# A change to a kernel

A Trainium2 kernel in raw Bass. Each change is traced through the code before it is run; then its result is given, and at the end why.

## The inputs

From the reference program:

~~~python
D_MODEL = 1024
BATCH = 1
SEQ = 256
DEPTH = 2
N_A_LAYERS = DEPTH // 2
N_B_LAYERS = DEPTH - N_A_LAYERS
D_FF = 2816
FFN_HALF = 0.5
SSM_EXPAND = 2
SSM_D_INNER = SSM_EXPAND * D_MODEL
SSM_HEAD_DIM = 64
SSM_HEADS = SSM_D_INNER // SSM_HEAD_DIM
SSM_GROUPS = 4
SSM_STATE = 128
SSM_CONV = 4
SSM_CHUNK = 256
SSM_CONV_DIM = SSM_D_INNER + 2 * SSM_GROUPS * SSM_STATE
SSM_IN_DIM = SSM_D_INNER + SSM_CONV_DIM + SSM_HEADS
ATT_HEAD_DIM = 64
ATT_HEADS = D_MODEL // ATT_HEAD_DIM
ATT_KV_HEADS = ATT_HEADS // 8
ATT_GROUP = ATT_HEADS // ATT_KV_HEADS
ATT_WINDOW = 128
ATT_BLOCK = ATT_WINDOW
REL_BUCKETS = 32
REL_MAX_DIST = ATT_WINDOW
EPS = 1e-6
DEPTH_2 = 1
CHUNK = 64
MLA_HEADS = 8
MLA_Q_RANK = 384
MLA_KV_RANK = 256
MLA_NOPE = 64
MLA_ROPE = 32
MLA_V = 64
MLA_QK = MLA_NOPE + MLA_ROPE
ROPE_THETA = 10000.0
Q_BLOCK = 128
RWKV_HEADS = 8
RWKV_HEAD = 64
RWKV_DIM = RWKV_HEADS * RWKV_HEAD
W_LORA = 64
A_LORA = 64
G_LORA = 128
LN_X_EPS = 64e-5
IN_COLS = MLA_COLS + RWKV_COLS
def setup_inputs(seed=0):
    out = dict(first_inputs(seed))
    for name, value in second_inputs(seed + 1).items():
        if name != "x":
            out[name + "_2"] = value
    return out
def setup_inputs(seed=0):
    import zlib
    import numpy as np
    out = dict(_drawn_inputs(seed))
    spreads = {}
    factors = {'ssm_conv_b': 3.432,
     'kv_norm': 2.757,
     'k_norm': 4.32,
     'attn_norm': 4.977,
     'q_norm': 4.944,
     'sinks': 4.679,
     'g_mix_2': 3.111,
     'g_cq_2': 6.339,
     'g_ckv_2': 3.778,
     'g_qnorm_2': 6.551,
     'g_knorm_2': 5.996,
     'g_attn_out_2': 29.693,
     'w2_2': 3.633,
     'a0_2': 4.321,
     'k_k_2': 25.031,
     'k_a_2': 3.288,
     'ln_x_w_2': 53.821,
     'ln_x_b_2': 56.321,
     'g_ffn_2': 23.89}
    for name, (base, spread) in spreads.items():
        noise = np.random.default_rng([zlib.crc32(name.encode()), seed]).standard_normal(out[name].shape)
        drawn = base * np.exp(spread * noise) if base else spread * noise
        out[name] = __import__('jax').numpy.asarray(drawn.astype(out[name].dtype))
    for name, factor in factors.items():
        out[name] = (out[name] * factor).astype(out[name].dtype)
    return out
~~~

## The kernel

This version passes the check below. Parts that the changes do not touch are left out, as marked.

~~~python
import math
from contextlib import ExitStack
import numpy as np
import concourse.bass as bass
from concourse import mybir
F32 = mybir.dt.float32
F32R = mybir.dt.float32r
BF16 = mybir.dt.bfloat16
I32 = mybir.dt.int32
U32 = mybir.dt.uint32
ALU = mybir.AluOpType
ACT = mybir.ActivationFunctionType
AX = mybir.AxisListType
P = 128
T = 256
TT = T // P
D = 1024
DC = D // P
# ... lines 19 to 24 left out
HD = 64
# ... lines 26 to 28 left out
BUCKETS = 32
# ... lines 30 to 35 left out
CH = T // RC
# ... lines 37 to 39 left out
SLOTS = 4
def layout(items):
    at, out = 0, {}
# ... lines 43 to 56 left out
        at, n = CONSTS[name]
# ... lines 58 to 96 left out
    put("outside", np.tile(np.where(inside, 0, NEG), (P, 1)))
# ... lines 98 to 122 left out
RING_PLAN = {
    **{f"ffn{k}": (FC // 2, [2, 2, 1, 1]) for k in range(4)},
    "ssm": (1, [11, 10, 10, 10]),
    "ssm_out": (GROUPS, [1, 1, 1, 1]),
    "kv": (1, [1, 1, 1, 0]),
    "attn": (4, [1, 1, 0, 0]),
    "attn_out": (2, [1, 1, 1, 1]),
    "rwkv": (1, [4, 4, 3, 3]),
    "mla": (1, [1, 1, 2, 2]),
    "mla_heads": (2, [1, 1, 0, 0]),
    "mix_out": (2, [1, 1, 1, 1]),
    "route": (PH, [1, 1, 1, 1]),
    "gate_u": (1, [(PRE - ROUTE_PRE) // 2, 0, (PRE - ROUTE_PRE) // 2, 0]),
    "peer_v": (PRE // 4, [1, 1, 1, 1]),
# ... lines 137 to 143 stand in the diff
SPLIT_RINGS = SPLIT_STAGES + ("mla", "peer_v", "peer_b") + OUT_RINGS
RING_OF = {"ssm": ("ssm", "ssm_out"), "attn": ("attn", "attn_out"), "mla": ("mla", "mla_heads"), "mix": ("mix_out",),
           "peer": ("route", "gate_u", "peer_v", "peer_b")}
# ... lines 147 to 155 stand in the diff
    split_norms = {norm_no[s]: len([x for x in SPLIT_STAGES if x in stages and norm_no[x] < norm_no[s]]) for s in norm_no}
    ring_order = [r for s in stages for r in RING_OF.get(s, (s,))]
    def use(stage, slot, i=0, nth=0):
        before = sum(RING_PLAN[r][0] * RING_PLAN[r][1][slot] for r in ring_order[:ring_order.index(stage)])
        return before + nth + i * RING_PLAN[stage][1][slot]
    def use_split(stage, slot, i=0, nth=0):
        order = [r for r in ring_order if r in SPLIT_RINGS]
        before = sum(RING_PLAN[r][0] * RING_PLAN[r][1][slot] for r in order[:order.index(stage)])
# ... lines 164 to 166 left out
    def S(name):
        if name not in sems:
            sems[name] = ctx.enter_context(nc.semaphore(name))
        return sems[name]
    def sb(name, shape, dt=F32):
        return ctx.enter_context(nc.sbuf_tensor(name, shape, dt))
    with ctx:
# ... lines 174 to 176 left out
        u_t = sb("u_t", [P, DC, T])
# ... lines 178 to 183 left out
        stat = sb("stat", [P, 16])
        credit = sb("credit", [P, 1])
        arena = sb("arena", [P, 28064])
        bank = [ctx.enter_context(nc.psum_tensor(f"bank{i}", [P, 512], F32)) for i in range(8)]
        ACC = bank[0:4]
        UP = bank[4:6]
        TP = bank[6:8]
        ROT = bank[4:8]
        def C(name, a=0, b=None):
            at, n = CONSTS[name]
            return con[:, at + a:at + (n if b is None else b)]
        def V(name, a=0, b=None):
            at, n = VECS[name]
            return vec[:, at + a:at + (n if b is None else b)]
        def VD(name, start, n=1):
            return vec[:, bass.ds(VECS[name][0] + start, n)]
        def area(at, *shape):
            n = int(np.prod(shape))
            a = arena[:, at:at + n]
            if len(shape) == 2:
                a = a.rearrange("p (a b) -> p a b", a=shape[0])
            if len(shape) == 3:
                a = a.rearrange("p (a b c) -> p a b c", a=shape[0], b=shape[1])
            return a
        def spread(col, n):
            return col.unsqueeze(2).broadcast_to([col.shape[0], col.shape[1], n])
        full = [S(f"slot_full{s}") for s in range(SLOTS)]
        freed = [S(f"slot_freed{s}") for s in range(SLOTS)]
        hi_made = [S(f"hi_made{s}") for s in range(SLOTS)]
        split_read = [S(f"split_read{s}") for s in range(SLOTS)]
        def load(sp, slot, src, stage, i=0, nth=0):
            sp.wait_ge(freed[slot], use(stage, slot, i, nth) + 1)
            sp.dma_start(ring[slot][:, 0:src.shape[-1]], src).then_inc(full[slot], 16)
        def arrived(pe, slot, stage, i=0, nth=0):
            pe.wait_ge(full[slot], (use(stage, slot, i, nth) + 1) * 16)
        def multiplied(eng, slot, stage, i=0, nth=0):
            eng.wait_ge(freed[slot], use(stage, slot, i, nth) + 2)
        def make_hi(act, slot, stage, i, nth=0):
# ... lines 222 to 224 left out
        def make_lo(dve, slot, stage, i, nth=0):
            dve.wait_ge(hi_made[slot], use_split(stage, slot, i, nth) + 1)
            dve.tensor_tensor(w_lo[slot][:, :], ring[slot][:, :], w_hi[slot][:, :].bitcast(F32),
                              ALU.subtract).then_inc(freed[slot], 1)
# ... lines 229 to 234 left out
        def lead_next(dve, before):
            for stage in stages[stages.index(before) + 1:][:1]:
                lead_vector(dve, stage, slice(0, 1))
        def project_first(pe, stage, *products, one_bank=False):
            for n, (out, slot, ring_stage, i, nth) in enumerate(products):
                multiplied(pe, slot, ring_stage, i, nth)
                for c in range(DC):
                    cols = slice(c * P, (c + 1) * P)
                    if c % 4 == 0:
                        pe.wait_ge(S("u_made" if c == 0 else "u_turned"), 2 * norm_no[stage] + 2)
# ... lines 245 to 254 left out
        def split_done(eng, slot, stage, i, nth=0):
# ... lines 256 to 261 left out
        def project_split(pe, out, slot, stage, i, nth=0):
# ... lines 263 to 268 left out
        def close_split(pe, b, slot, stage, i, last=False):
            multiplied(pe, slot, stage, i)
            for q in range(4):
                rows, cols = slice((q // 2) * P, (q // 2 + 1) * P), slice((q % 2) * 512, (q % 2 + 1) * 512)
# ... lines 273 to 277 left out
        def project(pe, out, slot, width=P):
            for c in range(DC):
                mm = pe.matmul(out, ring[slot][:, c * width:(c + 1) * width], u_t[:, c, :],
                               start=(c == 0), stop=(c == DC - 1))
            return mm
# ... lines 283 to 288 left out
        def clear_acc(pe, updates):
            pe.wait_ge(S("h_updated"), 4 * updates + 1)
# ... lines 291 to 318 left out
        def out_vector(dve, stage, src):
# ... lines 320 to 326 left out
            lead_next(dve, stage.removesuffix("_out"))
            update_h(dve, 1.0, upd[stage.removesuffix("_out")], stage)
        def rstd(act, out, src, n, eps):
            act.activation(out, src, ACT.Ln, scale=1.0 / n, bias=eps)
            act.drain()
            return act.activation(out, out, ACT.Exp, scale=-0.5)
# ... lines 333 to 338 stand in the diff
            return rows[:, q // 2, (q % 2) * 512:(q % 2 + 1) * 512]
        def norm_scalar(act, s):
            m, split = norm_no[s], s in SPLIT_STAGES
            act.preload_act_table_set(LOG_AND_EXP)
            act.wait_ge(S("in_loaded"), 32)
            for q in range(4):
                tt = q // 2
                act.wait_ge(S("h_loaded"), 16)
                act.wait_ge(S("h_updated"), max(4 * upd[s] - 2 + q, 1))
                act.activation(half_of(norm_square, q), half_of(h, q), ACT.Square, accum_out=stat[:, q:q + 1])
                act.drain()
                if q % 2 == 0:
                    act.activation(stat[:, 4 + tt:5 + tt], stat[:, q:q + 1], ACT.Identity, scale=1.0 / D,
                                   bias=stat[:, 14:15])
                else:
                    act.activation(stat[:, 8 + tt:9 + tt], stat[:, q:q + 1], ACT.Ln, scale=1.0 / D,
                                   bias=stat[:, 4 + tt:5 + tt])
# ... lines 356 to 366 stand in the diff
                act.wait_ge(S("u_made"), 2 * m + 2)
                for q in range(4):
                    if q % 2:
                        act.wait_ge(S("u_turned"), 2 * m + q // 2 + 1)
                    act.activation(quarter(u_hi, q), quarter(u_t, q), ACT.Copy).then_inc(S("u_t_split"), 1)
        def norm_vector(dve, s):
            m, split = norm_no[s], s in SPLIT_STAGES
            gain = GAIN[s]
            def rows(tt):
                dve.wait_ge(S("norm_root"), 2 * m + tt + 1)
                for q in (2 * tt, 2 * tt + 1):
                    dve.tensor_scalar(half_of(norm_u, q), half_of(h, q), stat[:, 10 + tt:11 + tt], None,
# ... lines 379 to 385 stand in the diff
                    dve.wait_ge(S("u_turned"), 2 * m + q // 2 + 1)
                for c in range(4):
                    ins = dve.scalar_tensor_tensor(quarter(u_lo, q)[:, c, :], TURNED[q][:, c * P:(c + 1) * P],
# ... lines 389 to 396 stand in the diff
                for q in range(4) if split else ():
                    dve.wait_ge(S("u_t_split"), q + 1)
                    dve.tensor_tensor(quarter(u_lo, q), quarter(u_t, q), quarter(u_hi, q).bitcast(F32),
                                      ALU.subtract).then_inc(S("u_split"), 1)
            else:
                turned(0, u_hi)
                rows(1)
                turned(2, u_hi)
                dve.drain()
                for q in (0, 2, 1, 3):
                    lo(q)
        def keep_busy(pe, n):
# ... lines 409 to 424 stand in the diff
        def u_t_ready(eng, s):
            eng.wait_ge(S("u_made"), 2 * norm_no[s] + 2)
            eng.wait_ge(S("u_turned"), 2 * norm_no[s] + 2)
        def u_split_ready(eng, stage, quarters=4):
            eng.wait_ge(S("u_split"), 4 * split_norms[norm_no[stage]] + quarters)
        def update_h(dve, scale, updates, ring_stage, last_slot=3):
            for q in range(4):
                if q < 3:
                    dve.wait_ge(S("acc_done"), 3 * updates + q + 1)
                else:
                    split_done(dve, last_slot, ring_stage, RING_PLAN[ring_stage][0] - 1)
# ... lines 436 to 443 stand in the diff
            return (0, i + 1, b), (1, i + 1, b), (2, i + b, 1 - b)
        def ffn_sync(sp, k):
            def tile(kind, i, b):
                load(sp, ffn_tile(kind, k, i, b)[0], io[("w1", "w3", "w2")[kind]][k, bass.ds(2 * i + b, 1), :, :],
# ... lines 448 to 453 stand in the diff
                        tile(*ahead)
            tile(2, FC // 2 - 1, 1)
        def ffn_tensor(pe, k, updates):
            stage = f"ffn{k}"
# ... lines 458 to 462 left out
            def down(b, i, last=False):
                pe.wait_ge(S("hid_ready"), base + 2 * i + b + 3)
                close_split(pe, b, 2 + b, stage, i, last)
# ... lines 466 to 478 stand in the diff
                split_done(act, *ffn_tile(1, k, i, b))
                act.activation(silu_buf[:, b, :], UP[b][:, 0:T], ACT.Silu).then_inc(S("silu_ready"), 1)
            act.preload_act_table(ACT.Silu)
            for kind in range(2):
                make_hi(act, *ffn_tile(kind, k, 0, 1))
            with act.Fori(0, FC // 2 - 1) as i:
                for b in range(2):
                    silu(b, i)
                    for kind, *at in ffn_next(k, i, b):
                        make_hi(act, *ffn_tile(kind, k, *at))
# ... lines 489 to 494 stand in the diff
            def gate(b, i):
                dve.wait_ge(S("silu_ready"), base + 2 * i + b + 1)
                dve.wait_ge(split_read[2 + b], use_split(stage, 2 + b, i) + 1)
                dve.tensor_tensor(x_hi[:, b, :], silu_buf[:, b, :], UP[b][:, T:2 * T], ALU.mult)
                dve.tensor_tensor(hid_buf[:, b, :], silu_buf[:, b, :], UP[b][:, T:2 * T], ALU.mult)
                dve.drain()
                dve.tensor_tensor(x_lo[:, b, :], hid_buf[:, b, :], x_hi[:, b, :].bitcast(F32),
# ... lines 502 to 507 stand in the diff
                    for kind, *at in ffn_next(k, i, b):
                        make_lo(dve, *ffn_tile(kind, k, *at))
# ... lines 510 to 515 stand in the diff
                "ffn3": "g_ffn3", "rwkv": "g_mix", "peer": "g_peer"}
        SYNC, POOL, SCALAR, VECTOR, TENSOR = {}, {}, {}, {}, {}
        x_pad = area(4096, 6, 260)
        convs = [area(at, 6, T) for at in (5696, 25984)]
        z_act = area(7232, 4, T)
        xdt = area(8256, TT, GI)
# ... lines 522 to 635 left out
        def ssm_scalar(act):
            def evict(G, m):
# ... lines 638 to 640 left out
                if m < 6:
                    act.activation(x_pad[:, m, CONV - 1:CONV - 1 + T], src, ACT.Copy)
                    col = (6 * G + m) * CONV + CONV - 1
                    act.activation(convs[G % 2][:, m, :], src, ACT.Identity, scale=V("conv_w", col, col + 1),
                                   bias=V("conv_b", 6 * G + m, 6 * G + m + 1)).then_inc(S("ssm_evicted"), 1)
# ... lines 646 to 667 left out
            def squares(G):
                act.wait_ge(S("y_gated"), G + 1)
                act.activation(y_sq[:, :, :], y_grp[:, :, :], ACT.Square).then_inc(S("y_squared"), 1)
            def roots(G):
                act.wait_ge(S("y_summed"), G + 1)
                rstd(act, y_root, TP[0][:, 0:T], GI, stat[:, 14:15]).then_inc(S("y_rooted"), 1)
# ... lines 674 to 683 left out
            act.activation(dt_work[H32, 0, :], bank[1][H32, 0:T], ACT.Identity,
                           bias=V("dt_bias")[H32, :]).then_inc(S("ssm_evicted"), 1)
# ... lines 686 to 691 left out
            act.activation(dt_work[H32, 1, :], dt_work[H32, 1, :], ACT.Ln, bias=C("ones", 0, 1)[H32, :]).then_inc(S("dt_log"), 1)
# ... lines 693 to 714 left out
        def ssm_vector(dve):
# ... lines 716 to 727 left out
            def convolve(G, *tiles_of):
                conv = convs[G % 2]
                for tap in range(CONV - 1):
                    for m in tiles_of:
# ... lines 732 to 734 left out
                        ins = dve.scalar_tensor_tensor(conv[:, m, :], x_pad[:, m, tap:tap + T], V("conv_w", col, col + 1),
                                                       conv[:, m, :], ALU.mult, ALU.add)
                        if tap == CONV - 2:
                            ins.then_inc(S("conv_done"), 1)
                    dve.drain()
            def times_dt(G):
                for tt in range(TT):
                    dve.wait_ge(S("x_turned"), 2 * G + tt + 1)
                    dt_of = dt_cols[:, 2 + tt, GHEADS * G:GHEADS * (G + 1)]
                    dve.tensor_tensor(xdt[:, tt, :].rearrange("p (r q) -> p r q", r=GHEADS),
                                      TP[tt][:, :].rearrange("p (r q) -> p r q", r=GHEADS),
                                      spread(dt_of, HD), ALU.mult).then_inc(S("xdt_ready"), 1)
# ... lines 747 to 764 left out
            def normed(G):
                dve.wait_ge(S("y_rooted"), G + 1)
                for k in range(4):
                    at = 4 * G + k
                    ins = dve.scalar_tensor_tensor(y_all[:, at, :], y_grp[:, k, :], V("g_gate", at, at + 1), y_root, ALU.mult,
                                                   ALU.mult)
                ins.then_inc(S("y_normed"), 1)
# ... lines 772 to 775 left out
            dve.wait_ge(S("rest_loaded"), 16)
# ... lines 777 to 787 left out
            dve.tensor_tensor_scan(dt_work[H32, 4, :], dt_work[H32, 3, :], dt_work[H32, 0, :], 0.0, ALU.mult,
                                   ALU.add).then_inc(S("acum_ready"), 1)
# ... lines 790 to 794 left out
            dve.tensor_copy(dt_cols[:, :, :], TP[0][:, 0:P].rearrange("p (a b) -> p a b", a=4)).then_inc(S("dt_cols_ready"), 1)
# ... lines 796 to 842 left out
                if b < 4 * GROUPS - 2:
                    lo(s + b + 2)
            lead_next(dve, "ssm")
# ... lines 846 to 865 stand in the diff
            pool.wait_ge(S("line_moved"), 16)
            pool.dma_start(bias_all[:, :, :], line_dram.unsqueeze(0).broadcast_to([P, 16, 384])).then_inc(S("line_moved"), 16)
# ... lines 868 to 911 stand in the diff
        bias_tile = area(9728, 2, 2, 384)
        prob = area(11264, 2, 2, 384)
        prob_t = area(12800, 2, 2, 384)
# ... lines 915 to 919 left out
        def attn_sync(sp):
            sp.wait_ge(S("bias_stored"), 16)
            sp.wait_ge(S("h_updated"), 4 * upd["attn"] + 1)
            def query(b, i):
                load(sp, b, io["w_q"][bass.ds(2 * i + b, 1), :, :], "attn", i)
            def table(b, i):
                sp.wait_ge(S("scored"), 4 * i + 2 * b + 2)
                for a in range(2):
                    rows = bias_dram[bass.ds(4 * i + 2 * b + a, 1), 127:127 + P * 383].rearrange(
                        "h (q y) -> q (h y)", y=383)
                    sp.dma_start(bias_tile[:, b, a, 0:P], rows[:, P:2 * P]).then_inc(S(f"bias_loaded{b}"), 16)
                    sp.dma_start(bias_tile[:, b, a, P:384], rows[:, 0:2 * P]).then_inc(S(f"bias_loaded{b}"), 16)
# ... lines 932 to 945 left out
        def attn_tensor(pe):
            def queries(b, i, first=False):
# ... lines 948 to 950 left out
                project(pe, Q[b][:, 0:T], b).then_inc(freed[b], 1)
            def query_sums(b, i):
                pe.wait_ge(S("qk_squared"), 2 * i + b + 3)
                pe.matmul(Q[b][:, T:2 * T], C("blk64"), at_sq[:, b, :], start=True, stop=True).then_inc(S("qk_summed"), 1)
# ... lines 955 to 970 left out
            def outputs(b, i):
                pe.wait_ge(S("o_ready"), 2 * i + b + 2)
                for a in range(2):
# ... lines 974 to 976 left out
                    pe.matmul(out[:, 0:P], v[:, 0:HD], prob_t[:, b, a, 0:P], start=True, stop=True)
                    pe.matmul(out[:, P:T], v[:, 0:HD], prob_t[:, b, a, P:2 * P], start=True, stop=False)
                    mm = pe.matmul(out[:, P:T], v[:, HD:P], prob_t[:, b, a, 2 * P:384], start=False, stop=True)
                mm.then_inc(S("o_done"), 1)
            def step(b, i, further=True, ahead=True):
# ... lines 982 to 984 left out
                outputs(b, i)
                if further:
                    queries(1 - b, i + 1 + b)
# ... lines 988 to 998 stand in the diff
            with pe.Fori(0, 2) as i:
                step(0, i)
                step(1, i)
# ... lines 1002 to 1006 left out
            out_tensor(pe, "attn_out", upd["attn"])
        def attn_scalar(act):
            def square(b, i):
                multiplied(act, b, "attn", i)
                act.activation(at_sq[:, b, :], Q[b][:, 0:T], ACT.Square).then_inc(S("qk_squared"), 1)
            def root(b, i):
                act.wait_ge(S("qk_summed"), 2 * i + b + 2)
                rstd(act, at_root[:, b, :], Q[b][:, T:2 * T], HD, stat[:, 14:15]).then_inc(S("qk_rooted"), 1)
            def exps(b, i):
# ... lines 1016 to 1022 left out
                act.activation(at_v[:, b:b + 1, :], v_all[:, bass.ds(i, 1), :], ACT.Copy)
            def step(b, i, further=True, ahead=True, more=True):
# ... lines 1025 to 1031 left out
                act.activation(o_all[:, bass.ds(2 * i + b, 1), :], OUT[:, 0:T].unsqueeze(1),
                               ACT.Copy).then_inc(S("o_ready"), 1)
                if more:
# ... lines 1035 to 1040 stand in the diff
            root(1, 0)
            exps(0, 0)
            square(0, 1)
# ... lines 1044 to 1052 left out
        def attn_vector(dve):
            def query(b, i):
                dve.tensor_copy(at_k[:, b:b + 1, :], k_all[:, bass.ds(i, 1), :])
                dve.wait_ge(S("qk_rooted"), 2 * i + b + 2)
                dve.scalar_tensor_tensor(q_t[:, b, :], Q[b][:, 0:T], V("q_norm"), at_root[:, b, :],
                                         ALU.mult, ALU.mult).then_inc(S("q_ready"), 1)
            def maxima(b, i):
# ... lines 1060 to 1062 left out
                for a in range(2):
                    dve.wait_ge(S("scores_done"), 2 * j1 - 1 + a)
                    dve.scalar_tensor_tensor(prob[:, b, a, :], SC[a][:, 0:384], HD ** -0.5,
                                             bias_tile[:, b, a, :], ALU.mult, ALU.add).then_inc(S("scored"), 1)
# ... lines 1067 to 1079 left out
            def normalise(b, i):
                st = at_stat[:, b, :, :]
                dve.wait_ge(S("prob_exp"), 2 * i + b + 1)
                dve.tensor_tensor(st[:, 3, :], st[:, 3, :], st[:, 4, :], ALU.add)
# ... lines 1084 to 1086 left out
                for n in range(4):
                    cols = slice(0, P) if n % 2 == 0 else slice(P, 384)
                    ins = dve.tensor_scalar(prob[:, b, n // 2, cols], prob[:, b, n // 2, cols],
                                            st[:, 5, n:n + 1], None, ALU.mult)
                    if n % 2:
                        ins.then_inc(S("prob_ready"), 1)
            def step(b, i, ahead=True):
                maxima(1 - b, i + b)
# ... lines 1095 to 1100 stand in the diff
            normalise(0, 0)
            with dve.Fori(0, 3) as i:
                step(0, i)
# ... lines 1104 to 1106 left out
        SYNC["attn"], TENSOR["attn"], SCALAR["attn"], VECTOR["attn"] = attn_sync, attn_tensor, attn_scalar, attn_vector
# ... lines 1108 to 1145 left out
        def rwkv_sync(sp):
# ... lines 1147 to 1149 left out
            sp.dma_start(w_wa, io["w_wa"]).then_inc(S("lora_loaded"), 16)
            sp.dma_start(w_g, io["w_g"]).then_inc(S("lora_loaded"), 16)
# ... lines 1152 to 1154 left out
        def rwkv_tensor(pe):
            pe.wait_ge(S("h_updated"), 4 * upd["rwkv"] + 1)
# ... lines 1157 to 1351 left out
        def rwkv_scalar(act):
            def gates(kind):
                dst, b0 = ((log_decay, "w0"), (a_gate, "a0"))[kind]
                act.wait_ge(S("lora_done"), kind + 1)
                for p in range(4):
                    ins = act.activation(dst[:, p, :], bank[4 + 2 * kind + p // 2][:, (p % 2) * T:(p % 2 + 1) * T], ACT.Sigmoid,
                                         bias=V(b0, p, p + 1))
                ins.then_inc(S("gates_ready"), 1)
            for k in range(14):
# ... lines 1361 to 1372 left out
                if k == 7:
                    act.wait_ge(S("kk_steps"), 1)
                    act.activation(rw_tmp, kk, ACT.Square).then_inc(S("kk_squared"), 1)
# ... lines 1376 to 1385 left out
                if k == 11:
                    act.activation(p_inv, cum, ACT.Exp, scale=-1.0).then_inc(S("p_ready"), 1)
# ... lines 1388 to 1391 left out
                if k == 13:
                    act.activation(rw_tmp, rw_tmp, ACT.Exp, scale=-0.5).then_inc(S("kk_rooted"), 1)
# ... lines 1394 to 1400 left out
            act.activation(lat_sq, lat[:, 0:5, :], ACT.Square).then_inc(S("lat_steps"), 1)
            def copies(G, done, *moves):
                act.wait_ge(S("inv_done"), 8 * G + done)
                for b, dst in moves:
                    ins = act.activation(row(dst), bank[b][:, :], ACT.Copy)
                ins.then_inc(S("inv_copied"), 1)
# ... lines 1407 to 1410 left out
            for G in range(2):
# ... lines 1412 to 1417 left out
                if not G:
                    act.wait_ge(S("lat_summed"), 1)
                    rstd(act, lat_root[:, 0, :], bank[7][:, 0:T], MLA_Q, stat[:, 14:15])
                    rstd(act, lat_root[:, 1, :], bank[7][:, T:2 * T], MLA_KV, stat[:, 14:15]).then_inc(S("lat_steps"), 1)
# ... lines 1422 to 1437 left out
            act.activation(rw_tmp, y_rw, ACT.Square).then_inc(S("y_rw_ready"), 1)
            root_head(act, 0, 1)
            act.wait_ge(S("y_rw_summed"), 2)
            for b in range(2):
                ins = rstd(act, flat(rw_tmp)[:, b * 512:(b + 1) * 512], bank[(4, 7)[b]][:, :], HD, stat[:, 15:16])
            ins.then_inc(S("y_rw_rooted"), 1)
        def rwkv_vector(dve):
            def by_pair(out, x, gain, op1=None, off=None):
                for p in range(4):
                    ins = dve.tensor_scalar(out[:, p, :], x[:, p, :], V(gain, p, p + 1),
# ... lines 1448 to 1451 left out
            for k in range(14):
# ... lines 1453 to 1456 left out
                dve.scalar_tensor_tensor(mixed[:, m, :], mixed[:, m, :], V("mu", m, m + 1), raw[:, m, 1:1 + T],
                                         ALU.mult, ALU.add).then_inc(S("rw_mixed"), 1)
# ... lines 1459 to 1480 left out
                if k == 10:
                    dve.wait_ge(S("head_sums"), 1)
                    for b in range(2):
                        ins = dve.tensor_scalar(flat(rw_tmp)[:, b * 512:(b + 1) * 512], bank[6 + b][:, :], 1e-24, None, ALU.max)
                    ins.then_inc(S("kk_steps"), 1)
# ... lines 1486 to 1517 left out
            def grams(G):
# ... lines 1519 to 1527 left out
                dve.tensor_tensor(all_of(NL), over(C("eye"), 8), all_of(AL), ALU.subtract).then_inc(S("inv_sum"), 1)
            def rest_of_grams(G):
                for b in range(4):
                    dve.tensor_tensor(U[:, b, :, :], gram_of(b)[:, :, 0:CH], over(C("up_strict"), 2), ALU.mult)
                    ins = dve.tensor_tensor(of_beta[G][:, b, :, :], gram_of(b)[:, :, CH:3 * CH],
                                            over(masks[:, CH:3 * CH], 2), ALU.mult)
                ins.then_inc(S("gram_read"), 1)
            def kappas(G, cc):
                dve.wait_ge(S("gram_done"), 4 * G + 3 + cc)
                for b in range(2):
                    ins = dve.tensor_tensor(of_kappa[G][:, 2 * b:2 * b + 2, cc, :], gram_of(2 + b), over(masks, 2), ALU.mult)
                ins.then_inc(S("lk_ready"), 1)
            def add(G, done, op, *moves):
                dve.wait_ge(S("inv_done"), 8 * G + done)
                for m, b in moves:
                    ins = dve.tensor_tensor(all_of(m), all_of(m), whole(b), op)
# ... lines 1544 to 1577 left out
            def sine_and_cosine():
# ... lines 1579 to 1583 left out
                dve.tensor_scalar(cos_t, cos_t, C("half"), None, ALU.add).then_inc(S("angles_ready"), 1)
            def scale_latents():
                dve.wait_ge(S("lat_steps"), 2)
                for c in range(5):
                    gain = V("g_cq", c, c + 1) if c < 3 else V("g_ckv", c - 3, c - 2)
                    ins = dve.scalar_tensor_tensor(lat[:, c, :], lat[:, c, :], gain, lat_root[:, c // 3, :], ALU.mult, ALU.mult)
                ins.then_inc(S("lat_ready"), 1)
# ... lines 1591 to 1593 left out
            add(0, 2, ALU.add, (N[0], 0), (NL, 1)).then_inc(S("inv_sum"), 1)
            add(0, 3, ALU.add, (N[0], 0), (NL, 1)).then_inc(S("inv_sum"), 1)
            mask_level(32)
            kappas(0, 0)
            add(0, 4, ALU.add, (N[0], 0), (NL, 1)).then_inc(S("inv_sum"), 1)
# ... lines 1599 to 1603 left out
            add(0, 8, ALU.subtract, (N[0], 6)).then_inc(S("inv_sum"), 1)
# ... lines 1605 to 1609 left out
            add(1, 2, ALU.add, (N[1], 0), (NL, 1)).then_inc(S("inv_sum"), 1)
            state_g(1)
            less_whole_turns()
            add(1, 3, ALU.add, (N[1], 0), (NL, 1)).then_inc(S("inv_sum"), 1)
# ... lines 1614 to 1630 left out
            for b in range(2):
                part = flat(y_rw)[:, b * 512:(b + 1) * 512]
                ins = dve.scalar_tensor_tensor(part, bank[5 + b][:, :], -1.0 / HD, part, ALU.mult, ALU.add)
            ins.then_inc(S("y_centred"), 1)
        SYNC["rwkv"], TENSOR["rwkv"], SCALAR["rwkv"], VECTOR["rwkv"] = rwkv_sync, rwkv_tensor, rwkv_scalar, rwkv_vector
# ... lines 1636 to 1703 left out
        def mla_tensor(pe):
# ... lines 1705 to 1724 left out
            def outputs(i):
                for a in range(2):
                    pe.wait_ge(S("mp_out"), 2 * i + a + 1)
                    out, vs = group(i)[0][a * HD:(a + 1) * HD, :], slice(a * HD, (a + 1) * HD)
# ... lines 1729 to 1754 left out
        def mla_scalar(act):
            def group(i):
                return head_banks(i)
            for i in range(4):
                for a in range(2):
                    act.wait_ge(S("m_max"), 2 * i + a + 1)
                    for n, cols in enumerate(blocks):
                        ins = act.activation(m_prob[:, a, cols], m_prob[:, a, cols], ACT.Exp,
# ... lines 1763 to 1778 left out
        def mla_vector(dve):
# ... lines 1780 to 1786 left out
            def queries_keys(i):
                for a in range(2):
                    dve.wait_ge(S("mqk_rooted"), 2 * i + a + 1)
                    for n, gain in enumerate(("g_qnorm", "g_knorm")):
                        cols = slice(n * T, (n + 1) * T)
                        ins = dve.scalar_tensor_tensor(qk_norm[Q_, a, cols], group(i)[a][Q_, cols], V(gain)[Q_, :],
# ... lines 1793 to 1807 left out
            for i in range(4):
# ... lines 1809 to 1820 left out
                for a in range(2):
# ... lines 1822 to 1824 left out
                    for n, cols in enumerate(blocks):
                        ins = dve.tensor_scalar(m_prob[:, a, cols], m_prob[:, a, cols], m_stat[:, a, 2, n:n + 1], None, ALU.mult)
# ... lines 1827 to 1832 left out
        SYNC["mla"], TENSOR["mla"], SCALAR["mla"], VECTOR["mla"] = mla_sync, mla_tensor, mla_scalar, mla_vector
# ... lines 1834 to 1843 left out
        SYNC["mix"], TENSOR["mix"], SCALAR["mix"], VECTOR["mix"] = mix_sync, mix_tensor, mix_scalar, mix_vector
# ... lines 1845 to 2076 left out
        def peer_vector(dve):
# ... lines 2078 to 2130 left out
            for k in range(3):
                ins = dve.tensor_copy(choice_t[:, k, :], ROT[k][:, 0:T])
# ... lines 2133 to 2156 left out
            for k in range(T // TG):
# ... lines 2158 to 2161 left out
                for t in range(TG):
                    at = token + t
                    ins = dve.tensor_scalar(one_a[:, g, t, :], C("iota"), choice_t[:, 0, at:at + 1], choice_t[:, 2, at:at + 1],
# ... lines 2165 to 2209 left out
        SYNC["peer"], TENSOR["peer"], SCALAR["peer"], VECTOR["peer"] = peer_sync, peer_tensor, peer_scalar, peer_vector
# ... lines 2211 to 2278 left out
def pack(x):
# ... lines 2280 to 2291 left out
    v = {
# ... lines 2293 to 2299 left out
        "k_norm": np.tile(x["k_norm"], 2)[:, None], "q_norm": np.tile(x["q_norm"][0], 2)[:, None],
# ... lines 2301 to 2315 left out
    kv = np.concatenate([w_kv[:, 0:64], w_kv[:, 0:64], w_kv[:, 64:128], w_kv[:, 64:128], w_kv[:, 128:256]], 1)
# ... lines 2317 to 2345 left out
def kernel(**inputs):
# ... lines 2347 to 2350 left out
    io = {k[3:]: nc.dram_tensor(k, a.shape, mybir.dt.from_np(a.dtype), kind="ExternalInput").ap()
          for k, a in arrays.items()}
    io["out"] = nc.dram_tensor("out", (T, D), F32, kind="ExternalOutput").ap()
# ... lines 2354 to 2356 left out
~~~

## The check

Each version is built for the chip and then run in the instruction-level simulator with its race detector on. The run must end, and the outputs must be finite and agree with the reference within bounds. A version can fail by a data race, a semaphore race, a deadlock, NaN or inf, wrong values, a read of memory that it has not written, or a refusal by the build. The simulator fills memory that was never written with NaN and refuses most reads of bytes that still belong to an earlier tile.

## Change 1, to the kernel above

~~~diff
--- before.py
+++ after.py
@@ -137,7 +137,7 @@
     "peer_b": ((NKEYS - PRE) // 2, [1, 1, 1, 1]),
 }
 SPLIT_STAGES = ("ffn0", "ffn1", "ffn2", "ffn3", "ssm", "rwkv", "peer")
-PLAIN_STAGES = ("kv", "attn", "peer")
+PLAIN_STAGES = ("attn", "peer")
 LOG_AND_EXP = "natural_log_exp_and_others"
 OUT_RINGS = ("ssm_out", "attn_out", "mix_out")
 FIRST_CONSTS = 4 * P
@@ -147,9 +147,9 @@
 LEAD = {**{f"ffn{k}": [(0, f"ffn{k}"), (1, f"ffn{k}"), (2, f"ffn{k}")] for k in range(4)},
         "ssm": [(n, "ssm") for n in range(4)],
         "rwkv": [(n, "rwkv") for n in range(4)]}
-STAGES = ["ffn0", "ssm", "ffn1", "kv", "ffn2", "attn", "ffn3", "rwkv", "mla", "mix", "peer"]
+STAGES = ["ffn0", "ssm", "ffn1", "ffn2", "kv", "attn", "ffn3", "rwkv", "mla", "mix", "peer"]
 def program(nc, io, stages=STAGES):
-    norm_no = {s: n for n, s in enumerate([s for s in stages if s not in ("mla", "mix")])}
+    norm_no = {s: n for n, s in enumerate([s for s in stages if s not in ("kv", "mla", "mix")])}
     sums = [s for s in stages if s not in ("kv", "rwkv", "mla")]
     upd = {s: len([x for x in stages[:stages.index(s)] if x in sums]) for s in stages}
     ffn_no = {s: n for n, s in enumerate([s for s in stages if s.startswith("ffn")])}
@@ -333,6 +333,8 @@
         norm_square = area(0, 2, D)
         norm_u = area(2 * D, 2, D)
         TURNED = (bank[6], bank[7], bank[5], bank[3])
+        TURNED_OF = {"attn": (bank[6], bank[7], bank[2], bank[3])}
+        HOLDS_KV = "ffn2"
         def quarter(u, q):
             return u[:, 4 * (q % 2):4 * (q % 2) + 4, (q // 2) * P:(q // 2 + 1) * P]
         def half_of(rows, q):
@@ -356,11 +358,14 @@
                     act.drain()
                     act.activation(stat[:, 10 + tt:11 + tt], stat[:, 8 + tt:9 + tt], ACT.Exp,
                                    scale=-0.5).then_inc(S("norm_root"), 1)
+            if s == "attn":
+                kv_squares(act)
             to = u_t if s in PLAIN_STAGES else u_hi
+            turned_at = TURNED_OF.get(s, TURNED)
             for q in (1, 3):
                 act.wait_ge(S("norm_turned"), 4 * m + q + 1)
                 for c in range(4):
-                    ins = act.activation(quarter(to, q)[:, c, :], TURNED[q][:, c * P:(c + 1) * P], ACT.Identity,
+                    ins = act.activation(quarter(to, q)[:, c, :], turned_at[q][:, c * P:(c + 1) * P], ACT.Identity,
                                          scale=V(GAIN[s], 4 + c, 5 + c))
                 ins.then_inc(S("u_turned"), 1)
             if split and s in PLAIN_STAGES:
@@ -379,7 +384,7 @@
                                       ALU.mult).then_inc(S("norm_rows"), 1)
             def turned(q, to):
                 dve.wait_ge(S("norm_turned"), 4 * m + q + 1)
-                dve.tensor_tensor(quarter(to, q), TURNED[q][:, :].rearrange("p (c t) -> p c t", c=4),
+                dve.tensor_tensor(quarter(to, q), TURNED_OF.get(s, TURNED)[q][:, :].rearrange("p (c t) -> p c t", c=4),
                                   spread(V(gain, 0, 4), P), ALU.mult).then_inc(S("u_made"), 1)
             def lo(q):
                 if q % 2:
@@ -389,8 +394,15 @@
                                                    V(gain, 4 * (q % 2) + c, 4 * (q % 2) + c + 1),
                                                    quarter(u_hi, q)[:, c, :].bitcast(F32), ALU.mult, ALU.subtract)
                 ins.then_inc(S("u_split"), 1)
+            if s == "attn":
+                dve.wait_ge(S("kv_turned"), 4)
             rows(0)
-            if s in PLAIN_STAGES:
+            if s == "attn":
+                kv_values(dve)
+                rows(1)
+                turned(0, u_t)
+                turned(2, u_t)
+            elif s in PLAIN_STAGES:
                 turned(0, u_t)
                 rows(1)
                 turned(2, u_t)
@@ -409,16 +421,18 @@
             for _ in range(n):
                 pe.matmul(bank[4][:, :], zeros[:, 0:P], zeros[:, :], start=True, stop=True)
         def norm_tensor(pe, s):
-            calm = s == stages[0] or stages[stages.index(s) - 1] == "kv"
+            calm = s in (stages[0], "attn")
             if not calm:
                 keep_busy(pe, 8)
             for q in range(4):
                 if q == 2 and not calm:
                     keep_busy(pe, 4)
-                pe.wait_ge(S("norm_rows"), 4 * norm_no[s] + q + 1)
+                if q == 2 and s == "attn":
+                    kv_sums(pe)
+                pe.wait_ge(S("norm_rows"), 4 * norm_no[s] + (4 if s == "attn" else q + 1))
                 for c in range(4):
                     at = (q % 2) * 512 + c * P
-                    mm = pe.transpose(TURNED[q][:, c * P:(c + 1) * P], norm_u[:, q // 2, at:at + P], C("ident"))
+                    mm = pe.transpose(TURNED_OF.get(s, TURNED)[q][:, c * P:(c + 1) * P], norm_u[:, q // 2, at:at + P], C("ident"))
                 mm.then_inc(S("norm_turned"), 1)
             if s in PLAIN_STAGES:
                 u_t_ready(pe, s)
@@ -436,8 +450,27 @@
                 part = half_of(h, q)
                 dve.scalar_tensor_tensor(part, ACC[q][:, :], scale, part, ALU.mult,
                                          ALU.add).then_inc(S("h_updated"), 1)
+        k_all = area(5200, 4, T)
+        v_all = area(6224, 4, P)
+        k_sq = area(6736, 2, T)
+        k_root = area(7248, 2, T)
+        rel = area(7760, 16)
+        bias_line = area(7776, 384)
+        bias_all = area(8192, 16, 384)
+        line_dram = nc.dram_tensor("line_dram", (16, 384), F32, kind="Internal").ap()
+        bias_dram = nc.dram_tensor("bias_dram", (16, P * 384), F32, kind="Internal").ap()
+        K_OUT, V_OUT, K_SUMS = bank[4:6], bank[7], bank[1]
         silu_buf = area(4 * D, 2, T)
         hid_buf = area(4 * D + 2 * T, 2, T)
+        def stage_of(k):
+            return f"ffn{k}"
+        def kv_turn(pe, q):
+            if q >= 2:
+                pe.wait_ge(S("kv_rows"), q - 1)
+            for c in range(4):
+                at = (q % 2) * 512 + c * P
+                mm = pe.transpose(TP[q % 2][:, c * P:(c + 1) * P], norm_u[:, q // 2, at:at + P], C("ident"))
+            mm.then_inc(S("kv_turned"), 1)
         def ffn_tile(kind, k, i, b):
             return (2 + b, f"ffn{k}", i, 0) if kind == 2 else (kind, f"ffn{k}", i, b)
         def ffn_next(k, i, b):
@@ -448,6 +481,9 @@
                      *ffn_tile(kind, k, i, b)[1:])
             for kind, b in ((0, 0), (1, 0), (2, 0), (0, 1), (1, 1)):
                 tile(kind, 0, b)
+            if stage_of(k) == HOLDS_KV:
+                sp.wait_ge(S("h_updated"), 4 * upd[HOLDS_KV] + 1)
+                sp.dma_start(rel[0:BUCKETS, :], io["rel_bias"]).then_inc(S("rel_loaded"), 16)
             with sp.Fori(0, FC // 2 - 1) as i:
                 for b in range(2):
                     for ahead in ffn_next(k, i, b):
@@ -466,13 +502,25 @@
             pe.wait_ge(S("hid_ready"), base + 1)
             project_first(pe, stage, *((UP[0][:, n * T:(n + 1) * T], *ffn_tile(n, k, 0, 0)) for n in range(2)), one_bank=True)
             clear_acc(pe, updates)
+            if stage == HOLDS_KV:
+                pe.wait_ge(S("rel_loaded"), 16)
+                pe.wait_ge(S("rest_loaded"), 16)
+                pe.matmul(TP[0][0:16, 0:384], rel[0:BUCKETS, :], C("onehot")[0:BUCKETS, :], start=True,
+                          stop=True).then_inc(S("line_done"), 1)
             with pe.Fori(0, FC // 2 - 1) as i:
                 up(1, i)
                 down(0, i)
                 up(0, i + 1)
                 down(1, i)
             up(1, FC // 2 - 1)
+            if stage == HOLDS_KV:
+                pe.wait_ge(S("line_ready"), 1)
+                kv_turn(pe, 0)
+                kv_turn(pe, 1)
             down(0, FC // 2 - 1)
+            if stage == HOLDS_KV:
+                kv_turn(pe, 2)
+                kv_turn(pe, 3)
             down(1, FC // 2 - 1, last=True)
         def ffn_scalar(act, k):
             def silu(b, i):
@@ -489,6 +537,13 @@
             silu(0, FC // 2 - 1)
             make_hi(act, *ffn_tile(2, k, FC // 2 - 1, 1))
             silu(1, FC // 2 - 1)
+            if stage_of(k) == HOLDS_KV:
+                for q in (1, 3):
+                    act.wait_ge(S("kv_turned"), q + 1)
+                    for c in range(4):
+                        ins = act.activation(quarter(u_t, q)[:, c, :], TP[1][:, c * P:(c + 1) * P], ACT.Identity,
+                                             scale=V("g_kv", 4 + c, 5 + c))
+                    ins.then_inc(S("kv_cols"), 1)
         def ffn_vector(dve, k):
             stage = f"ffn{k}"
             base = FC * ffn_no[stage]
@@ -502,6 +557,10 @@
                                   ALU.subtract).then_inc(S("hid_ready"), 1)
             for kind in range(2):
                 make_lo(dve, *ffn_tile(kind, k, 0, 1))
+            if stage == HOLDS_KV:
+                dve.wait_ge(S("line_done"), 1)
+                dve.tensor_tensor(bias_line[0:16, :], TP[0][0:16, 0:384], C("outside")[0:16, :],
+                                  ALU.add).then_inc(S("line_ready"), 1)
             with dve.Fori(0, FC // 2 - 1) as i:
                 for b in range(2):
                     gate(b, i)
@@ -510,6 +569,11 @@
             gate(0, FC // 2 - 1)
             make_lo(dve, *ffn_tile(2, k, FC // 2 - 1, 1))
             gate(1, FC // 2 - 1)
+            if stage == HOLDS_KV:
+                for q in (0, 2):
+                    dve.wait_ge(S("kv_turned"), q + 1)
+                    dve.tensor_tensor(quarter(u_t, q), TP[0][:, :].rearrange("p (c t) -> p c t", c=4),
+                                      spread(V("g_kv", 0, 4), P), ALU.mult).then_inc(S("kv_rows"), 1)
             lead_next(dve, stage)
             update_h(dve, 0.5, upd[stage], stage)
         GAIN = {"ffn0": "g_ffn0", "ssm": "g_ssm", "ffn1": "g_ffn1", "kv": "g_kv", "ffn2": "g_ffn2", "attn": "g_attn",
@@ -846,20 +910,9 @@
             update_h(dve, 1.0, upd["ssm"], "ssm_out", last_slot=(s + 4 * GROUPS - 1) % 4)
         POOL["ssm"] = ssm_pool
         SYNC["ssm"], TENSOR["ssm"], SCALAR["ssm"], VECTOR["ssm"] = ssm_sync, ssm_tensor, ssm_scalar, ssm_vector
-        k_all = area(5200, 4, T)
-        v_all = area(6224, 4, P)
-        k_sq = area(6736, 2, T)
-        k_root = area(7248, 2, T)
-        rel = area(7760, 16)
-        bias_line = area(7776, 384)
-        bias_all = area(8192, 16, 384)
-        line_dram = nc.dram_tensor("line_dram", (16, 384), F32, kind="Internal").ap()
-        bias_dram = nc.dram_tensor("bias_dram", (16, P * 384), F32, kind="Internal").ap()
         def kv_sync(sp):
             for n in range(3):
                 load(sp, n, io["w_kv"][n, :, :], "kv")
-            sp.wait_ge(S("h_updated"), 4 * upd["kv"] + 1)
-            sp.dma_start(rel[0:BUCKETS, :], io["rel_bias"]).then_inc(S("rel_loaded"), 16)
         def kv_pool(pool):
             pool.wait_ge(S("line_ready"), 1)
             pool.dma_start(line_dram, bias_line[0:16, :]).then_inc(S("line_moved"), 16)
@@ -868,44 +921,42 @@
             pool.wait_ge(S("line_moved"), 32)
             pool.dma_start(bias_dram.rearrange("h (p y) -> p h y", p=P), bias_all[:, :, :]).then_inc(S("bias_stored"), 16)
         def kv_tensor(pe):
-            for n in range(2):
-                arrived(pe, n, "kv")
-                project(pe, ROT[n][:, 0:T], n).then_inc(freed[n], 1)
+            pe.wait_ge(S("kv_rows"), 2)
+            pe.wait_ge(S("kv_cols"), 2)
             arrived(pe, 2, "kv")
             for tt in range(TT):
                 for c in range(DC):
-                    mm = pe.matmul(ROT[2][:, tt * P:(tt + 1) * P], u_t[:, c, tt * P:(tt + 1) * P],
+                    mm = pe.matmul(V_OUT[:, tt * P:(tt + 1) * P], u_t[:, c, tt * P:(tt + 1) * P],
                                    ring[2][:, c * P:(c + 1) * P], start=(c == 0), stop=(c == DC - 1))
             mm.then_inc(freed[2], 1)
-            pe.wait_ge(S("rel_loaded"), 16)
-            pe.wait_ge(S("rest_loaded"), 16)
-            pe.matmul(ACC[0][0:16, 0:384], rel[0:BUCKETS, :], C("onehot")[0:BUCKETS, :], start=True,
-                      stop=True).then_inc(S("line_done"), 1)
+            for n in range(2):
+                arrived(pe, n, "kv")
+                project(pe, K_OUT[n][:, 0:T], n).then_inc(freed[n], 1)
+        def kv_sums(pe):
             pe.wait_ge(S("qk_squared"), 2)
-            pe.matmul(ROT[3][:, :], C("blk64"), k_sq.rearrange("p a b -> p (a b)"), start=True,
+            pe.wait_ge(S("h_updated"), 4 * upd["attn"] + 1)
+            pe.matmul(K_SUMS[:, :], C("blk64"), k_sq.rearrange("p a b -> p (a b)"), start=True,
                       stop=True).then_inc(S("qk_summed"), 1)
-        def kv_scalar(act):
+        def kv_squares(act):
             for n in range(2):
                 multiplied(act, n, "kv")
-                act.activation(k_sq[:, n, :], ROT[n][:, 0:T], ACT.Square).then_inc(S("qk_squared"), 1)
+                act.activation(k_sq[:, n, :], K_OUT[n][:, 0:T], ACT.Square).then_inc(S("qk_squared"), 1)
+        def kv_root(act):
             act.wait_ge(S("qk_summed"), 1)
-            rstd(act, k_root, ROT[3][:, :].rearrange("p (a b) -> p a b", a=2), HD, stat[:, 14:15]).then_inc(S("qk_rooted"), 1)
-        def kv_vector(dve):
-            dve.wait_ge(S("line_done"), 1)
-            dve.tensor_tensor(bias_line[0:16, :], ACC[0][0:16, 0:384], C("outside")[0:16, :],
-                              ALU.add).then_inc(S("line_ready"), 1)
+            rstd(act, k_root, K_SUMS[:, :].rearrange("p (a b) -> p a b", a=2), HD, stat[:, 14:15]).then_inc(S("qk_rooted"), 1)
+        def kv_values(dve):
             multiplied(dve, 2, "kv")
             for i in range(4):
                 vs = slice((i // 2) * HD, (i // 2 + 1) * HD)
                 dve.tensor_copy(v_all[:, i, :].rearrange("p (a b) -> p a b", a=TT),
-                                ROT[2][:, 0:T].rearrange("p (a b) -> p a b", a=TT)[:, :, vs])
+                                V_OUT[:, 0:T].rearrange("p (a b) -> p a b", a=TT)[:, :, vs])
+        def kv_keys(dve):
             dve.wait_ge(S("qk_rooted"), 1)
             for i in range(4):
-                dve.scalar_tensor_tensor(k_all[:, i, :], ROT[i // 2][:, 0:T], V("k_norm"), k_root[:, i // 2, :],
+                dve.scalar_tensor_tensor(k_all[:, i, :], K_OUT[i // 2][:, 0:T], V("k_norm"), k_root[:, i // 2, :],
                                          ALU.mult, ALU.mult).then_inc(S("k_ready"), 1)
-            lead_next(dve, "kv")
         POOL["kv"] = kv_pool
-        SYNC["kv"], TENSOR["kv"], SCALAR["kv"], VECTOR["kv"] = kv_sync, kv_tensor, kv_scalar, kv_vector
+        SYNC["kv"], TENSOR["kv"] = kv_sync, kv_tensor
         at_sq = area(8192, 2, T)
         at_root = area(8704, 2, T)
         q_t = area(9216, 2, T)
@@ -988,11 +1039,12 @@
                 if ahead:
                     scores(b, i + 1)
             pe.wait_ge(S("h_updated"), 4 * upd["attn"] + 1)
-            pe.wait_ge(S("k_ready"), 4)
             queries(0, 0, first=True)
+            pe.wait_ge(S("qk_rooted"), 1)
             queries(1, 0, first=True)
             query_sums(0, 0)
             query_sums(1, 0)
+            pe.wait_ge(S("k_ready"), 4)
             scores(0, 0)
             queries(0, 1)
             scores(1, 0)
@@ -1035,6 +1087,7 @@
                     exps(1 - b, i + b)
                 if further:
                     square(1 - b, i + 1 + b)
+            kv_root(act)
             square(0, 0)
             square(1, 0)
             root(0, 0)
@@ -1095,6 +1148,7 @@
                 if ahead:
                     query(b, i + 1)
                 normalise(1 - b, i + b)
+            kv_keys(dve)
             query(0, 0)
             query(1, 0)
             maxima(0, 0)
~~~

### Trace

1. Hunks in order.
- Lists: `kv` leaves PLAIN_STAGES and `norm_no`. STAGES becomes ffn1, ffn2, kv, attn, so norm numbers are ffn0 0, ssm 1, ffn1 2, ffn2 3, attn 4, ffn3 5, rwkv 6, peer 7.
- `TURNED_OF` gives attn banks 6, 7, 2, 3. `HOLDS_KV = "ffn2"`.
- norm_scalar, norm_vector and norm_tensor: attn gains `kv_squares`, `kv_values`, `kv_sums`, a wait on `kv_turned` 4, and a wait for all four `norm_rows`.
- The kv areas are declared earlier. `kv_turn` is new: transposes of `norm_u` into TP (banks 6, 7), with semaphores `kv_rows` and `kv_turned`.
- ffn_sync: load of `rel`. ffn_tensor: line matmul into TP[0], then four kv_turn calls.
- ffn_scalar: TP[1] to u_t quarters 1 and 3, `kv_cols`. ffn_vector: `bias_line`, then TP[0] to u_t quarters 0 and 2, `kv_rows`.
- kv stage: V into bank 7, K into banks 4 and 5, sums into bank 1. Scalar and Vector bodies go to the attn stage.
- attn: `kv_root`, `kv_keys`, and the `k_ready` wait moved behind the query work.

2. Counts. `upd`: ffn0 0, ssm 1, ffn1 2, ffn2 3, kv and attn 4. `sp.wait_ge(S("h_updated"), 4 * upd[HOLDS_KV] + 1)` is 13, reached when ffn1's update ends. Can that block Sync while Vector's lead for ffn2 still needs tiles? The first five ffn2 tiles are issued before this wait, and the lead uses slots 0, 1 and 2, which are among them. It closes. Ring counts follow `ring_order`, which now has ffn2 before kv, matching the new issue order on every queue.

3. Areas. silu_buf is 4096..4608 and hid_buf 4608..5120. k_all starts at 5200, v_all 6224..6736, k_sq ..7248, k_root ..7760, rel ..7776, bias_line ..8160, bias_all 8192..14336. norm_u is 2048..4096. No printed ffn buffer overlaps these. The ssm areas that do overlap belong to work before ffn1, and `h_updated` 13 lies after that.

4. Line matmul. `pe.matmul(TP[0][0:16, 0:384], rel[0:BUCKETS, :], C("onehot")...)` waits for `rel_loaded` 16 and `rest_loaded` 16, so both operands are written. Bank 6 held ffn2's turned quarter 0, which Vector's `lo(0)` also reads. The part of project_first that waits on the low half is left out, so that order is not shown. Vector waits `line_done` 1, adds `outside`, and gives `line_ready` 1. PE waits `line_ready` before kv_turn(0), so bank 6 is free of that reader.

5. Contents of norm_u during ffn2. Rows are normalised without gain (`half_of(h, q)` times the root), and h is the state after ffn1, the same state kv used before. g_kv is applied at eviction. The next writer is attn's `rows(0)`, behind `dve.wait_ge(S("kv_turned"), 4)`. That closes.

6. kv_turn, with its reuse of TP by hand.
- kv_turn(0): writes bank 6; kv_turned 1.
- kv_turn(1): writes bank 7; kv_turned 2.
- down(0, last).
- kv_turn(2): `pe.wait_ge(S("kv_rows"), q - 1)` is kv_rows >= 1; writes bank 6; kv_turned 3.
- kv_turn(3): kv_rows >= 2; writes bank 7; kv_turned 4.

Readers:
- Vector, q = 0: kv_turned 1, reads TP[0], kv_rows 1.
- Vector, q = 2: kv_turned 3, reads TP[0], kv_rows 2.
- Scalar, q = 1: kv_turned 2, four activations reading TP[1], the last giving kv_cols 1.
- Scalar, q = 3: kv_turned 4, reads TP[1], kv_cols 2.

For bank 6, kv_turn(2) follows Vector's read through kv_rows 1. For bank 7, does kv_turn(3) follow Scalar's four reads for q = 1? Its only wait is on kv_rows, and that semaphore is incremented by Vector alone. Scalar's completion is in kv_cols, which PE does not consult until kv_tensor's `pe.wait_ge(S("kv_cols"), 2)`.

7. Search for an indirect order in step 6. Vector between kv_rows 1 and 2 waits only for kv_turned 3, a PE event. Vector's `gate(1, FC // 2 - 1)` waits for the last `silu_ready`, but Scalar gives that before its kv reads, so it carries nothing about them. `down(0, FC // 2 - 1)` sits before kv_turn(2) and waits on `hid_ready` and slot 2; its products come from earlier Scalar work. `close_split` waits are on a ring slot, and no Scalar act after the kv activations is among the printed ones. So Scalar's read of bank 7 for quarter 1 and PE's write of quarter 3 into the same bytes have no order.

The path through Vector is two tensor_tensor passes plus PE transposes, against four activations on Scalar, so the values may come out right in a favourable run, yet nothing fixes it. The Trainium skill's PSUM page says a TensorE write against a ScalarE access of one bank × quadrant is not arbitrated but raises PSUM_COLLISION, and that a guard must be by bank × quadrant.

8. u_t in the kv stage. PE waits kv_rows 2 and kv_cols 2, so all four quarters are written. V_OUT is bank 7, after Scalar's last read. K_OUT, banks 4 and 5, is after gate(1) and silu(1), which precede kv_rows 2 and kv_cols 2 on their engines. attn's overwrite of u_t follows norm_turned, and the transposes come after the kv projections on PE; MATMULs complete in program order.

9. attn norm. Transposes wait norm_rows 4*4+4 = 20, so both `rows` and kv_values (bank 7 read) are done. Banks 2 and 3 were read by update_h earlier on Vector. kv_sums writes bank 1 after h_updated 17. Can it deadlock? Scalar gives norm_root before kv_squares; Vector's rows(1) needs those roots and kv slot 2; PE q = 0 needs 20; kv_sums needs qk_squared 2, and Scalar gives it after the roots with K already multiplied. No cycle.

10. attn body. Vector's kv_keys waits qk_rooted 1, from kv_root after kv_sums; scores wait k_ready 4. Query squares into at_sq (8192, inside bias_all) follow loads issued behind `bias_stored` 16. Q and SC banks are left out. How the caller treats a stage without SCALAR or VECTOR entries is left out as well.

11. Weighing. The first fault met is in ffn2's tail: kv_turn(3) writes bank 7 guarded by Vector's kv_rows, while the quarter 1 data there is read by Scalar. The missing order exists on every schedule, although an actual overlap depends on timing, and a detector that goes by ordering should report it. Wrong values would follow if the write overtook the reads. The forecast is a data race on PSUM bank 7.

Verdict before the run: it fails with a data race (chance of passing: 9 in 100).

### Result

The version failed with a data race.

~~~text
PsumBankConflict: PSUM bank conflict (core 0): PE WRITE(bank7) and the earlier Activation READ(bank7) both use PSUM bank 7, partitions 0-31, and nothing orders them: the earlier instruction is Activation instruction #526 and engine PE is only synchronized with Activation instructions through #522.
Prior Instruction I-1876 : ACT Activation out=[dt.float32@u_t_set+1792:[[2048, 128], [1, 128]]] in=[dt.float32@bank7_set+384:[[512, 128], [1, 128]], 0, dt.float32@vec_set+47:[[297, 128], [1, 1]], 0] func=ActivationFunctionType.Identity  update:S[kv_cols]++1
Current Instruction I-9355 :  PE Matmult wait:S[kv_rows]>=2 out=[dt.float32@bank7_set:[[512, 128], [1, 128]]] in=[dt.float32@con_set:[[2788, 128], [1, 128]], dt.float32@arena_set+3584:[[28064, 128], [1, 128]]] start_tensor_calc=True stop_tensor_calc=True is_transpose=True tile_size=(128, 128) tile_position=(0, 0) 
~~~

## Trying a fix

Steps 6 and 7: `kv_turn(3)` is the Matmult waiting `kv_rows` >= 2; Activation I-1876 is Scalar's quarter 1 read of bank 7. Quarter 3 must wait for `kv_cols` 1. Likewise unordered within Vector, `kv_keys` writes `k_all` and `query` reads it without a drain.

~~~diff
--- before.py
+++ after.py
@@ -467,5 +467,5 @@
         def kv_turn(pe, q):
             if q >= 2:
-                pe.wait_ge(S("kv_rows"), q - 1)
+                pe.wait_ge(S("kv_cols" if q % 2 else "kv_rows"), 1)
             for c in range(4):
                 at = (q % 2) * 512 + c * P
@@ -956,4 +956,5 @@
                 dve.scalar_tensor_tensor(k_all[:, i, :], K_OUT[i // 2][:, 0:T], V("k_norm"), k_root[:, i // 2, :],
                                          ALU.mult, ALU.mult).then_inc(S("k_ready"), 1)
+            dve.drain()
         POOL["kv"] = kv_pool
         SYNC["kv"], TENSOR["kv"] = kv_sync, kv_tensor
~~~

Each bank now waits for its own reader: bank 6 for Vector's first `kv_rows`, bank 7 for Scalar's first `kv_cols`. Scalar needs only `kv_turned` 2 and the last `silu(1)`, both fed by earlier PE work, so no cycle appears. Second increments follow `kv_turned` 3 and 4, so the counts stay safe. The drain orders `k_all` before its copies. The left-out attention banks and areas remain the main risk. Chance of passing: 83 in 100.

The patched version passed the check.

The run confirms that the two hunks together pass; neither was run alone, so the need for the drain is not proven, and the patched version was not run on a chip. The `kv_cols` wait cures the fault. It gives up the overlap of quarter 3's transposes with Scalar's quarter 1 read, which was the fault; the stage order stays. The drain could also stand in `attn_vector`, between `kv_keys(dve)` and `query(0, 0)`.

## Why change 1 failed

The deciding rule comes from the message and the Trainium skill's PSUM page: a TensorE write and a ScalarE read of one bank and quadrant must be ordered. On a chip an overlap raises PSUM_COLLISION and can corrupt data; whether they overlap there is not run. Before the change, `kv` took its own norm, whose four quarters used the four different banks of `TURNED`, so no quarter rewrote another's bank.

The trace in hindsight. The forecast of a data race on PSUM bank 7 was right. Step 6 decided it by naming, for each bank, its reader and the semaphore that reader increments; step 7 then searched for an indirect order and found none. The result bears that search out.

Step 10 passed over `query(0, 0)`, which copies slice 0 of `k_all` on the same engine that has written it in `kv_keys`, with no wait or drain between. That slice is the first of the four written, so three other Vector instructions stand between its write and the copy. The patched version drains between the two; whether the missing drain alone fails is not run.

Steps 4 and 10 left parts open on left-out lines: the rest of `project_first`, the Q and SC banks, and stages without SCALAR or VECTOR entries. The patched version passes with those lines unchanged.

To carry over. When a change reuses PSUM banks that different engines evacuate, check for each bank that the rewriting instruction is ordered after that bank's own reader, by a wait on that reader's semaphore or through a chain of other waits.
